# A change to a kernel

A Trainium2 kernel in raw Bass. Each change is traced through the code before it is run; then its result is given, and at the end why.

## The inputs

From the reference program:

~~~python
D_MODEL = 1024
BATCH = 1
SEQ = 512
DEPTH = 2
DEC_BATCH = 1
DEC_SEQ = 32
PAST_LEN = 128
CHUNK = 64
N_EVEN = (DEPTH + 1) // 2
N_ODD = DEPTH // 2
ALPHA = (2 * DEPTH) ** 0.25
BETA = (8 * DEPTH) ** -0.25
LN_EPS = 1e-5
D_MIX = D_MODEL
GLA_HEADS = 4
GLA_DV = D_MIX // 2 // GLA_HEADS
GLA_DK = GLA_DV // 2
GLA_GATE_RANK = 16
GLA_GATE_TAU = 16.0
POOL_GROUPS = 4
POOL_WIDTH = D_MIX // 2
POOL_CH = POOL_WIDTH // POOL_GROUPS
POOL_WINDOWS = (2, 4, 8, 16)
POOL_HIST = 15
D_IN_EVEN = 2 * GLA_HEADS * GLA_DK + 2 * GLA_HEADS * GLA_DV + GLA_GATE_RANK + POOL_WIDTH
MLA_HEADS = 8
MLA_NOPE = 64
MLA_ROPE = 32
MLA_V = 64
MLA_Q_RANK = 256
MLA_KV_RANK = 128
ROPE_THETA = 10000.0
ATTN_Q_BLOCK = 128
MLA_SCALE = (MLA_NOPE + MLA_ROPE) ** -0.5
GMLP_GROUPS = 4
GMLP_WIDTH = D_MIX - MLA_HEADS * MLA_V
GMLP_CH = GMLP_WIDTH // GMLP_GROUPS
GMLP_CHUNK = 128
D_IN_ODD = MLA_Q_RANK + MLA_KV_RANK + MLA_ROPE + 2 * GMLP_WIDTH
N_GROUPS = 4
EXPERTS_PER_GROUP = 8
TOP_K = 2
~~~

The reference program's inputs, by name, type and shape:

~~~text
x_prompt: float32 [1, 512, 1024]
x_sample: float32 [1, 32, 1024]
state_gla: float32 [1, 1, 4, 64, 128]
state_pool: float32 [1, 1, 15, 512]
cache_mla_ckv: float32 [1, 1, 128, 128]
cache_mla_kpe: float32 [1, 1, 128, 32]
w_in_even: float32 [1, 1024, 2064]
w_gate_up: float32 [1, 16, 256]
b_gate: float32 [1, 256]
gla_norm_g: float32 [1, 128]
pool_w: float32 [1, 4, 128, 128]
pool_scale: float32 [1, 512]
w_out_even: float32 [1, 1024, 1024]
w_in_odd: float32 [1, 1024, 1440]
mla_q_norm_g: float32 [1, 256]
mla_w_uq: float32 [1, 256, 768]
mla_kv_norm_g: float32 [1, 128]
mla_w_uk: float32 [1, 128, 512]
mla_w_uv: float32 [1, 128, 512]
gmlp_norm_g: float32 [1, 512]
gmlp_norm_b: float32 [1, 512]
gmlp_ws: float32 [1, 4, 128, 128]
gmlp_bs: float32 [1, 4, 128]
w_out_odd: float32 [1, 1024, 1024]
ln_mix_g: float32 [2, 1024]
ln_mix_b: float32 [2, 1024]
router_group_w: float32 [2, 1024, 4]
router_group_b: float32 [2, 4]
router_expert_w: float32 [2, 1024, 32]
router_expert_b: float32 [2, 32]
expert_w1: float32 [2, 32, 1024, 256]
expert_w3: float32 [2, 32, 1024, 256]
expert_w2: float32 [2, 32, 256, 1024]
ln_ffn_g: float32 [2, 1024]
ln_ffn_b: float32 [2, 1024]
~~~

## The kernel

This version passes the check below. Parts that the changes do not touch are left out, as marked.

~~~python
import concourse.bass as bass
from concourse import mybir
from contextlib import ExitStack
import numpy as np
F32 = mybir.dt.float32
I32 = mybir.dt.int32
U32 = mybir.dt.uint32
ALU = mybir.AluOpType
ACT = mybir.ActivationFunctionType
AX = mybir.AxisListType
P = 128
DM = 1024
KT = DM // P
SEQ, DEC, PAST = 512, 32, 128
TOK = SEQ + DEC
ROWS = [128, 128, 128, 128, 32]
NT = len(ROWS)
DEPTH = 2
ALPHA = float((2 * DEPTH) ** 0.25)
EPS = 1e-5
NE, DE = 32, 256
NG, EPG = 4, 8
# ... lines 23 to 28 left out
HALF = DM // 2
# ... lines 30 to 38 left out
def constant_table():
# ... lines 40 to 56 left out
    for w in (2, 4, 8, 16):
        inside = (i[:, None] <= i[None, :]) & (i[:, None] > i[None, :] - w)
        count = np.minimum(i[None, :] + 1, w)
        put(c, f"first{w}", inside / count - np.eye(P))
        put(c, f"window{w}", inside / w - np.eye(P))
        before = (i[:, None] - P) > (i[None, :] - w)
# ... lines 63 to 68 left out
    ang = (pos[:, None] * inv[None, :]).astype(np.float32).reshape(NT, P, 16).transpose(1, 0, 2)
    put(c, "upto", (i[:, None] <= i[None, :]) * 1.0)
    put(c, "cos", np.cos(ang).reshape(P, NT * 16))
    put(c, "sin", np.sin(ang).reshape(P, NT * 16))
    groups = {"all": ["ident"], "route": ["tri_strict", "tri_incl", "ones", "iota", "iota_slot", "valid", "assignment", "fills", "pairs", "half"],
              "rope": ["cos", "sin", "upto"]}
    groups["even"] = [n for n in c if all(n not in g for g in groups.values())]
    c = {n: c[n] for g in ("all", "route", "even", "rope") for n in groups[g]}
    at, places = 0, {}
    for g in ("all", "route", "even", "rope"):
        first = at
        for name in groups[g]:
            places[name] = (at - first, c[name].shape[1])
            at += c[name].shape[1]
        places["group " + g] = (first, at - first)
    return np.ascontiguousarray(np.concatenate(list(c.values()), 1).astype(np.float32)), places
class Constants:
    def __init__(self, nc, ctx, S, group, name):
        first, width = S.places["group " + group]
        self.places, self.tile = S.places, ctx.enter_context(nc.sbuf_tensor(name, [P, width], F32))
        self.source = S.d["constants"][:, first:first + width]
    def __call__(self, name):
        at, width = self.places[name]
        return self.tile[:, at:at + width]
class Stage(ExitStack):
    def __init__(self, nc, prefix):
        super().__init__()
        self.nc, self.prefix, self.sems = nc, prefix, []
    def sb(self, name, shape, dt=F32):
        return self.enter_context(self.nc.sbuf_tensor(self.prefix + name, shape, dt))
    def sem(self, name):
        self.sems.append(self.nc.alloc_semaphore(self.prefix + "s_" + name))
        return self.sems[-1]
    def __exit__(self, *exc):
        out = super().__exit__(*exc)
        if exc[0] is None and self.sems:
            self.nc.clear_and_free_semaphores(self.sems)
            self.nc.all_engine_barrier()
        return out
class Chain:
    def __init__(self, sem):
        self.sem, self.n = sem, 0
    def inc(self, ins):
        ins.then_inc(self.sem, 1)
        self.n += 1
        return self.n
class Norm:
    def __init__(self, nc, sb, sem, name):
        self.nc = nc
        self.g, self.b = sb(name + "_g", [P, DM]), sb(name + "_b", [P, DM])
        self.st, self.mv = sb(name + "_st", [P, 2, 12]), sb(name + "_mv", [P, 2, 2])
        self.ve, self.rstd = (sb(name + s, [P, 2]) for s in ("_ve", "_rstd"))
        self.var, self.root, self.centred, self.scaled, self.done = (sem(name + s) for s in ("_var", "_root", "_centred", "_scaled", "_done"))
        self.chain = Chain(sem(name + "_dve"))
    def link(self, dve, ins):
        dve.wait_ge(self.chain.sem, self.chain.inc(ins))
    def vector(self, dve, t, n, src, dst):
        self.statistics(dve, t, n, src)
        self.centre(dve, t, n, src)
        if t == NT - 1:
            dve.wait_ge(self.done, t)
            self.finish(dve, t, n, src, dst)
    def statistics(self, dve, t, n, src):
        V, i = self.nc.vector, t % 2
        for h in range(2):
            ins = V.bn_stats(self.st[0:n, i, 6 * h:6 * h + 6], src[0:n, h * HALF:(h + 1) * HALF])
        self.link(dve, ins)
        self.link(dve, V.bn_aggr(self.mv[0:n, i, :], self.st[0:n, i, :]))
        self.link(dve, V.tensor_scalar(self.ve[0:n, i:i + 1], self.mv[0:n, i, 1:2], EPS, None, ALU.add))
        V.reciprocal(self.ve[0:n, i:i + 1], self.ve[0:n, i:i + 1]).then_inc(self.var, 1)
    def centre(self, dve, t, n, src):
        V, i = self.nc.vector, t % 2
        V.scalar_tensor_tensor(src[0:n, :], src[0:n, :], self.mv[0:n, i, 0:1], self.g[0:n, :], ALU.subtract, ALU.mult).then_inc(self.centred, 1)
    def finish(self, dve, t, n, src, dst):
        V, i = self.nc.vector, t % 2
        dve.wait_ge(self.root, t + 1)
        dve.wait_ge(self.centred, t + 1)
        V.scalar_tensor_tensor(dst[0:n, :], src[0:n, :], self.rstd[0:n, i:i + 1], self.b[0:n, :], ALU.mult, ALU.add).then_inc(self.done, 1)
    def scalar(self, act, t, n):
        A, i = self.nc.scalar, t % 2
        act.wait_ge(self.var, t + 1)
        A.activation(self.rstd[0:n, i:i + 1], self.ve[0:n, i:i + 1], ACT.Sqrt).then_inc(self.root, 1)
    def pool(self, pool, t, n, src, dst):
        G, i = self.nc.gpsimd, t % 2
        if t < NT - 1:
            pool.wait_ge(self.root, t + 1)
            pool.wait_ge(self.centred, t + 1)
            G.tensor_scalar(src[0:n, :], src[0:n, :], self.rstd[0:n, i:i + 1], None, ALU.mult).then_inc(self.scaled, 1)
            pool.wait_ge(self.scaled, t + 1)
            G.tensor_tensor(dst[0:n, :], src[0:n, :], self.b[0:n, :], ALU.add).then_inc(self.done, 1)
class Weights(Stage):
    W13, W2 = KT * 2 * DE, 2 * DM
    def __init__(self, nc, S, layer):
        super().__init__(nc, f"w{layer}_")
        self.S, self.layer, self.more = S, layer, None
        self.in13 = [self.sem(f"in13_{j}") for j in range(2 + len(EXTRA))]
        self.in2 = [self.sem(f"in2_{j}") for j in range(2 + len(EXTRA))]
        self.place, self.turn, loads = {}, {}, [0, 0]
        for m in range(PEELED):
            self.place[m] = 2 + EXTRA.index(m) if m in EXTRA else sum(loads) % 2
            self.turn[m] = 1
            if m not in EXTRA:
                loads[self.place[m]] += 1
                self.turn[m] = loads[self.place[m]]
        self.short = PEELED // 2 - loads[0]
    def at(self, j):
        size = self.W13 + self.W2
        return self.S.shared[:, j * size:(j + 1) * size] if j < 2 else self.more[:, (j - 2) * size:(j - 1) * size]
    def w13(self, j):
        return self.at(j)[:, 0:self.W13].rearrange("p (i h k n) -> p i h k n", i=2, h=2, k=4)
    def w2(self, j):
        return self.at(j)[:, self.W13:].rearrange("p (f n) -> p f n", f=2)
    def load13(self, sp, e, j):
        for i, name in enumerate(("expert_w1", "expert_w3")):
            sp.dma_start(self.w13(j)[:, i, :, :, :], self.S.d[name][self.layer, bass.ds(e, 1), :, :].rearrange("e (h p k) n -> p (e h) k n", h=2, k=4)).then_inc(self.in13[j], 16)
    def load2(self, sp, e, j):
        sp.dma_start(self.w2(j), self.S.d["expert_w2"][self.layer, bass.ds(e, 1), :, :].rearrange("e (p f) n -> p (e f) n", f=2)).then_inc(self.in2[j], 16)
    def load_first(self, sp, places):
        for m in range(PEELED):
            if self.turn[m] == 1 and self.place[m] in places:
                self.load13(sp, m, self.place[m])
                self.load2(sp, m, self.place[m])
def out_products(T, lower, upper, t, catT, wo):
    n = ROWS[t]
    if t < 4:
        for h, bank in enumerate((lower, upper)):
            for k in range(KT):
                mm = T.matmul(bank[0:n, :], catT[:, k, 0:n], wo[:, k, h * HALF:(h + 1) * HALF], start=(k == 0), stop=(k == KT - 1))
    else:
        for k in range(KT):
            for q in range(4):
                mm = T.matmul(lower[DEC * q:DEC * (q + 1), 0:256], catT[:, k, 0:n], wo[:, k, q * 256:(q + 1) * 256], start=(k == 0), stop=(k == KT - 1))
    return mm
def residual(V, lower, upper, t, x_tok, s):
    n = ROWS[t]
    parts = [(lower[0:n, :], HALF), (upper[0:n, :], HALF)] if t < 4 else [(lower[DEC * q:DEC * (q + 1), 0:256], 256) for q in range(4)]
    for i, (y, width) in enumerate(parts):
        cols = slice(i * width, (i + 1) * width)
        ins = V.scalar_tensor_tensor(s[0:n, cols], x_tok[0:n, t, cols], ALPHA, y, ALU.mult, ALU.add)
    return ins
def even_mixer(nc, S, W):
    bank, x_tok, ident = S.bank, S.x_tok, S.ident("ident")
# ... lines 211 to 215 left out
    with Stage(nc, "m0_") as ctx:
        sb, sem = ctx.sb, ctx.sem
# ... lines 218 to 220 left out
        wo = sb("wo", [P, KT, DM])
# ... lines 222 to 253 left out
        s = sb("s", [P, DM])
        ln = Norm(nc, sb, sem, "mix")
# ... lines 256 to 269 left out
        D = S.d
        @block.sync
        def _(sp):
            sp.dma_start(x_tok[:, 0:2, :], D["x_prompt"][0, 0:256, :].rearrange("(t p) d -> p t d", p=P)).then_inc(x_in, 16)
            sp.dma_start(S.ident.tile[:], S.ident.source).then_inc(c_in, 16)
            sp.dma_start(x_tok[:, 2:4, :], D["x_prompt"][0, 256:512, :].rearrange("(t p) d -> p t d", p=P)).then_inc(x_in, 16)
            sp.dma_start(x_tok[0:DEC, 4, :], D["x_sample"][0]).then_inc(x_in, 16)
# ... lines 277 to 283 left out
            for t, dst in ((3, S.o["gla_state_prompt"]), (4, S.o["gla_state_sample"])):
                sp.wait_ge(d_st, CDONE[t + 1])
                src = state if t == 3 else state_s
                for h in range(2):
                    sp.dma_start(dst[0, 0].rearrange("(m h) k v -> h k m v", h=2)[h], src[64 * h:64 * h + 64, :, h, :]).then_inc(S.out_done, 16)
            for t in range(NT):
                sp.wait_ge(ln.done, t + 1)
                n = ROWS[t]
                sp.dma_start(S.x_rows.rearrange("(t h) c -> t (h c)", h=2)[t * P:t * P + n, :], x_tok[0:n, t, :]).then_inc(S.x_stored, 16)
            sp.wait_ge(S.out_done, 64)
        @block.scalar
        def _(act):
# ... lines 296 to 308 left out
            act.dma_start(ln.g[:], D["ln_mix_g"][0:1, :].to_broadcast([P, DM])).then_inc(small, 16)
            act.dma_start(ln.b[:], D["ln_mix_b"][0:1, :].to_broadcast([P, DM])).then_inc(small, 16)
            for i in range(2 * NT):
# ... lines 312 to 314 left out
                A.activation(xT[:, 4 * h:4 * h + 4, t * P:t * P + n], bank[i % 4][:].rearrange("p (k n) -> p k n", k=4)[:, :, 0:n], ACT.Copy).then_inc(a_xT, 1)
            act.wait_ge(p_g, 1)
            for h in range(2):
                ins = A.activation(gT[0:GR, h * 272:(h + 1) * 272], bank[4 + h][0:GR, 0:272], ACT.Copy)
            ins.then_inc(a_g, 1)
            def evacuate(t, c):
# ... lines 321 to 331 left out
                dst = (qk[0:n, t % 2, :], v[0:n, t % 2, :], r[0:n, t % 2, :], xp[0:n, t % 3, :])[c]
                src = bank[c % 2][0:n, :] if t < 4 else bank[0][DEC * c:DEC * (c + 1), :]
                A.activation(dst, src, ACT.Copy).then_inc(in_sb, 1)
            for c in range(4):
                evacuate(0, c)
            for t, n in enumerate(ROWS):
# ... lines 338 to 344 left out
                alink(A.activation(zb[0:n, :], za[0:n, :], ACT.Exp, scale=-1.0))
                A.activation(za[0:n, :], zb[0:n, :], ACT.Ln, bias=1.0).then_inc(a_gate, 1)
# ... lines 347 to 353 left out
                A.activation(e1[:, 1, :, 0:n], dm_[:, :, 0:n], ACT.Exp, scale=-1.0)
# ... lines 355 to 361 left out
                A.activation(er[0:n, :], r[0:n, t % 2, :], ACT.Exp, scale=-1.0).then_inc(a_er, 1)
                act.wait_ge(p_k2, t + 1)
                A.activation(k2t[0:n, :], bank[4][0:n, 0:256], ACT.Copy).then_inc(a_k2, 1)
# ... lines 365 to 367 left out
                A.activation(mixT[:, :, 0:n], bank[6][:].rearrange("p (g n) -> p g n", g=4)[:, :, 0:n], ACT.Copy).then_inc(a_mix, 1)
# ... lines 369 to 371 left out
                for g in range(4):
                    ins = A.activation(catT[:, 4 + g, 0:n], bank[6][:, g * P:g * P + n], ACT.Copy, scale=pscale[:, g:g + 1])
# ... lines 374 to 384 left out
                A.activation(catT[:, 0:4, 0:n], bank[6][:].rearrange("p (g n) -> p g n", g=4)[:, :, 0:n], ACT.Copy).then_inc(a_c, 1)
                ln.scalar(act, t, n)
        @block.vector
        def _(dve):
            V = nc.vector
            def link(ins):
                dve.wait_ge(dch.sem, dch.inc(ins))
# ... lines 392 to 397 left out
            for t, n in enumerate(ROWS):
                nch, w_ = NCH[t], min(64, n)
                st = state if t < 4 else state_s
# ... lines 401 to 418 left out
                for h in range(2):
                    hs = slice(64 * h, 64 * h + 64)
                    V.scalar_tensor_tensor(q1[hs, :, h, 0:n], z5[hs, 0:2, 0:n], GK ** -0.5, e1[hs, 0, :, 0:n], ALU.mult, ALU.mult)
                V.scalar_tensor_tensor(q2[:, :, 0:n], z5[:, 0:2, 0:n], GK ** -0.5, e1[:, 3, :, 0:n], ALU.mult, ALU.mult)
                V.tensor_tensor(k1[:, :, 0:n], z5[:, 2:4, 0:n], e1[:, 1, :, 0:n], ALU.mult)
                link(V.tensor_tensor(k2[:, :, 0:n], z5[:, 2:4, 0:n], e1[:, 2, :, 0:n], ALU.mult))
                dve.sem_inc(d_q, 1)
                dve.wait_ge(a_er, t + 1)
                link(V.tensor_scalar(er[0:n, :], er[0:n, :], 1.0, None, ALU.add))
                link(V.reciprocal(er[0:n, :], er[0:n, :]))
                V.tensor_tensor(r[0:n, t % 2, :], r[0:n, t % 2, :], er[0:n, :], ALU.mult).then_inc(d_r, 1)
# ... lines 430 to 433 left out
                for c in range(nch):
                    dve.wait_ge(p_sps, t + 1)
                    dve.wait_ge(p_oc, CDONE[t] + c + 1)
                    for m in range(2):
                        for h in range(2):
                            hs = slice(64 * h, 64 * h + 64)
                            ins = V.scalar_tensor_tensor(st[hs, m, h, :], st[hs, m, h, :], e1[hs, 3, m, c * 64 + w_ - 1:c * 64 + w_],
                                                         bank[5 - c][hs, (2 * m + h) * P:(2 * m + h + 1) * P], ALU.mult, ALU.add)
# ... lines 442 to 444 left out
                link(V.tensor_scalar(ssq[0:n, :], ssq[0:n, :], 1.0 / GV, EPS, ALU.mult, ALU.add))
# ... lines 446 to 449 left out
                for h in range(GH):
                    hs = slice(h * GV, (h + 1) * GV)
                    ins = V.scalar_tensor_tensor(co[0:n, hs], bank[7][0:n, hs], rs[0:n, h:h + 1], r[0:n, t % 2, hs], ALU.mult, ALU.mult)
                ins.then_inc(d_o, 1)
                if t >= 1:
                    dve.wait_ge(ln.done, t)
                dve.wait_ge(p_y, t + 1)
                link(residual(V, bank[2], bank[3], t, x_tok, s))
                dve.sem_inc(d_y, 1)
                ln.vector(dve, t, n, s, x_tok[:, t, :])
        @block.gpsimd
        def _(pool):
            G = nc.gpsimd
            pool.wait_ge(small, 176)
            for t, n in enumerate(ROWS):
                pool.wait_ge(d_r, t + 1)
                G.tensor_tensor(r[0:n, t % 2, :].rearrange("p (h v) -> p h v", h=GH), r[0:n, t % 2, :].rearrange("p (h v) -> p h v", h=GH),
                                gn[0:n, :].unsqueeze(1).to_broadcast([n, GH, GV]), ALU.mult).then_inc(g_r, 1)
                if t >= 3:
                    pool.wait_ge(in_sb, 4 * t + 4)
                    dst = S.o["pool_state_prompt"] if t == 3 else S.o["pool_state_sample"]
                    pool.dma_start(dst[0, 0], xp[n - 15:n, t % 3, :]).then_inc(S.out_pool, 16)
                ln.pool(pool, t, n, s, x_tok[:, t, :])
            pool.wait_ge(ln.done, NT)
            pool.wait_ge(S.out_pool, 32)
        @block.tensor
        def _(pe):
            T = nc.tensor
            pe.wait_ge(c_in, 16)
            for t, n in enumerate(ROWS):
                if t == 0:
                    pe.wait_ge(x_in, 48)
                for h in range(2):
# ... lines 483 to 485 left out
                    for q in range(4):
                        k = 4 * h + q
                        mm = T.transpose(bank[i % 4][:, q * P:q * P + n], x_tok[0:n, t, k * P:(k + 1) * P], ident[0:n, 0:n])
# ... lines 489 to 516 left out
            for t, n in enumerate(ROWS):
                nch, w_ = NCH[t], min(64, n)
                st = state if t < 4 else state_s
# ... lines 520 to 561 left out
                for g, win in enumerate((2, 4, 8, 16)):
                    now = C(f"first{win}" if t == 0 else f"window{win}")[0:n, 0:n]
# ... lines 564 to 568 left out
                    for i, (rows, window) in enumerate(parts):
# ... lines 570 to 575 left out
                for c in range(nch):
# ... lines 577 to 580 left out
                    for m in range(2):
                        mm = T.matmul(bank[7][c * 64:c * 64 + w_, m * 256:(m + 1) * 256], q2[:, m, c * 64:c * 64 + w_],
                                      st[:, m, :, :], start=False, stop=(c == nch - 1 and m == 1), skip_group_check=True)
# ... lines 584 to 597 left out
def odd_mixer(nc, S, W):
    bank, x_tok, ident, D = S.bank, S.x_tok, S.ident("ident"), S.d
    KEYS = SEQ + PAST + DEC
    FIRST, FW = [0, AW, AW + MW], [AW, MW, MW]
    KPOS = [0, 128, 256, 384, SEQ + PAST]
    with Stage(nc, "m1_") as ctx:
        sb = ctx.sb
# ... lines 605 to 608 left out
        with Stage(nc, "m1w_") as wc, ExitStack() as inner:
# ... lines 610 to 658 left out
            def _(sp):
                for t, n in enumerate(ROWS):
# ... lines 661 to 670 left out
            def _(act):
# ... lines 672 to 679 left out
                for dst, src in ((qg, D["mla_q_norm_g"][0:1, :].to_broadcast([P, QR])), (kg, D["mla_kv_norm_g"][0:1, :].to_broadcast([P, P])),
# ... lines 681 to 683 left out
                    act.dma_start(dst[:], src).then_inc(small, 16)
                def evacuate(t, c):
                    n, i = ROWS[t], 3 * t + c
                    act.wait_ge(p_in, i + 1)
                    src = bank[i % 2][0:n, 0:FW[c]] if t < 4 else bank[0][DEC * c:DEC * (c + 1), 0:FW[c]]
                    if c == 0:
# ... lines 690 to 692 left out
                        A.activation(lat[0:n, t % 2, :], src, ACT.Copy).then_inc(in_sb, 1)
                    elif c == 1:
                        A.activation(u[0:n, t, :], src, ACT.Gelu_apprx_tanh).then_inc(in_sb, 1)
                    else:
                        if t >= 2:
                            act.wait_ge(p_gate, t - 1)
                        A.activation(gv[0:n, t % 2, :], src, ACT.Gelu_apprx_tanh).then_inc(in_sb, 1)
# ... lines 700 to 717 left out
                for t, n in enumerate(ROWS):
# ... lines 719 to 725 left out
                    A.activation(cqT[:, :, 0:n], bank[3][:, 0:256].rearrange("p (k n) -> p k n", k=2)[:, :, 0:n], ACT.Copy)
                    A.activation(ckvT[:, KPOS[t]:KPOS[t] + n], bank[3][:, 256:256 + n], ACT.Copy).then_inc(a_cqT, 1)
# ... lines 728 to 732 left out
                    for h in range(2):
                        ins = A.activation(qr[0:n, 4 * h:4 * h + 4, :].rearrange("p h d -> p (h d)"), bank[4 + h][0:n, 0:4 * QW], ACT.Copy)
# ... lines 735 to 739 left out
                    for h in range(2):
                        ins = A.activation(qT[0:QW, 4 * h:4 * h + 4, t * P:t * P + n], bank[6 + h][0:QW, :].rearrange("p (h n) -> p h n", h=4)[:, :, 0:n], ACT.Copy)
                    ins.then_inc(a_qT, 1)
                for i in range(8):
# ... lines 744 to 747 left out
                    A.activation(kT[0:MN, 2 * pair, keys], bank[i % 4][0:MN, 0:width], ACT.Copy)
                    A.activation(kT[0:MN, 2 * pair + 1, keys], bank[i % 4][MN:P, 0:width], ACT.Copy).then_inc(a_k, 1)
            @block.vector
            def _(dve):
                V = nc.vector
                def link(ins):
                    dve.wait_ge(dch.sem, dch.inc(ins))
# ... lines 755 to 766 left out
                def statistics(t):
                    n = ROWS[t]
                    dve.wait_ge(a_ss, t + 1)
                    V.tensor_scalar(ss[0:n, t % 2, 0:1], ss[0:n, t % 2, 0:1], 1.0 / QR, EPS, ALU.mult, ALU.add)
                    link(V.tensor_scalar(ss[0:n, t % 2, 1:2], ss[0:n, t % 2, 1:2], 1.0 / P, EPS, ALU.mult, ALU.add))
# ... lines 772 to 775 left out
                    link(V.tensor_scalar(vve[0:n, :], vmv[0:n, 1:2], EPS, None, ALU.add))
                    V.reciprocal(vve[0:n, :], vve[0:n, :]).then_inc(d_vv, 1)
                def rotate(dst, x1, x2, tmp, cos, sin):
                    V.tensor_tensor(tmp[0], x1, cos, ALU.mult)
                    V.tensor_tensor(tmp[1], x2, sin, ALU.mult)
                    V.tensor_tensor(tmp[2], x1, sin, ALU.mult)
                    link(V.tensor_tensor(tmp[3], x2, cos, ALU.mult))
                    V.tensor_tensor(dst[0], tmp[0], tmp[1], ALU.subtract)
                    return V.tensor_tensor(dst[1], tmp[2], tmp[3], ALU.add)
                R2 = MR // 2
                for t, n in enumerate(ROWS):
# ... lines 787 to 792 left out
                    V.scalar_tensor_tensor(cqn[0:n, i, :], lat[0:n, i, 0:QR], rs[0:n, i, 0:1], qg[0:n, :], ALU.mult, ALU.mult)
                    V.scalar_tensor_tensor(ckvn[0:n, t, :], lat[0:n, i, QR:QR + P], rs[0:n, i, 1:2], kg[0:n, :], ALU.mult, ALU.mult).then_inc(d_n, 1)
# ... lines 795 to 798 left out
                    V.tensor_scalar(gv[0:n, i, :], gv[0:n, i, :], vmv[0:n, 0:1], vrs[0:n, :], ALU.subtract, ALU.mult).then_inc(d_vs, 1)
# ... lines 800 to 806 left out
                    for g in range(4):
                        gs = slice(g * P, (g + 1) * P)
                        ins = V.scalar_tensor_tensor(u[0:n, t, gs], bank[2][0:n, gs], bs[0:n, g:g + 1], u[0:n, t, gs], ALU.add, ALU.mult)
# ... lines 810 to 813 left out
                for i, (slot, rows) in enumerate([(t, P) for t in range(4)] + [(4, PAST), (5, DEC)]):
# ... lines 815 to 817 left out
            def _(pool):
                G = nc.gpsimd
                G.memset(qT[QW:P, :, :], 0.0).then_inc(g_zero, 1)
                G.memset(kT[QW:P, :, :], 0.0).then_inc(g_zero, 1)
                pool.wait_ge(g_zero, 2)
                pool.wait_ge(small, 128)
                for t, n in enumerate(ROWS):
                    i = t % 2
                    pool.wait_ge(d_vs, t + 1)
                    pool.wait_ge(gch.sem, gch.inc(G.tensor_tensor(gv[0:n, i, :], gv[0:n, i, :], vg[0:n, :], ALU.mult)))
                    G.tensor_tensor(gv[0:n, i, :], gv[0:n, i, :], vb[0:n, :], ALU.add).then_inc(g_vn, 1)
                pool.wait_ge(g_vn, NT)
            @block.tensor
            def _(pe):
# ... lines 832 to 862 left out
                for t, n in enumerate(ROWS):
# ... lines 864 to 912 left out
                for i, (at, rows) in enumerate([(0, P), (128, P), (256, P), (384, P), (SEQ, PAST), (SEQ + PAST, DEC)]):
# ... lines 914 to 916 left out
        with Stage(nc, "m1a_") as ac:
            ab, sem = ac.sb, ac.sem
            wo = ab("wo", [P, KT, DM])
# ... lines 920 to 926 left out
            catT, s = free[:, 0:KT * P].rearrange("p (k n) -> p k n", k=KT), free[:, KT * P:KT * P + DM]
            ln = Norm(nc, ab, sem, "mix")
# ... lines 929 to 933 left out
            KB = [[(k, k * P, P) for k in range(t + 1)] for t in range(4)] + [[(4, SEQ, PAST), (5, SEQ + PAST, DEC)]]
# ... lines 935 to 943 left out
            def _(sp):
                sp.dma_start(ln.g[:], D["ln_mix_g"][1:2, :].to_broadcast([P, DM])).then_inc(ln_in, 16)
                sp.dma_start(ln.b[:], D["ln_mix_b"][1:2, :].to_broadcast([P, DM])).then_inc(ln_in, 16)
                sp.dma_start(wo[:], D["w_out_odd"][0].rearrange("(k p) n -> p k n", p=P)).then_inc(wo_in, 16)
                W.load_first(sp, range(2))
                for t, n in enumerate(ROWS):
                    sp.wait_ge(ln.done, t + 1)
                    sp.dma_start(S.x_rows.rearrange("(t h) c -> t (h c)", h=2)[t * P:t * P + n, :], x_tok[0:n, t, :]).then_inc(S.x_stored, 16)
            @block.tensor
            def _(pe):
                T = nc.tensor
                def scores(i):
                    t, h = items[i]
                    n, first = ROWS[t], KB[t][0][1]
                    if i >= 3:
                        pe.wait_ge(a_p, i - 2)
                    T.matmul(bank[i % 3][0:n, 0:WIDTH[t]], qT[:, h, t * P:t * P + n], kT[:, h, first:first + WIDTH[t]], start=True, stop=True).then_inc(p_s, 1)
                def turn(i):
# ... lines 962 to 966 left out
                    for b, (_, at, rows) in enumerate(KB[t]):
# ... lines 968 to 970 left out
                def weigh(pair):
                    t, h = items[2 * pair]
                    n = ROWS[t]
                    pe.wait_ge(d_pT, 2 * pair + 2)
                    if h == 0 and t >= 1:
                        pe.wait_ge(a_o, t)
                    for b, (slot, _, rows) in enumerate(KB[t]):
                        for e in range(2):
                            mm = T.matmul(bank[5][MV * e:MV * (e + 1), h // 2 * P:h // 2 * P + n], val[0:rows, slot, (h + e) * MV:(h + e + 1) * MV],
                                          pT[0:rows, (2 * pair + e) % 4, b, 0:n], start=(h == 0 and b == 0), stop=(h == MH - 2 and b == len(KB[t]) - 1),
                                          skip_group_check=True)
                    mm.then_inc(p_o, 1)
# ... lines 983 to 997 left out
                for i in range(N_ITEMS):
                    if i + 2 < N_ITEMS:
                        scores(i + 2)
                    if i >= 2 and i % 2 == 0:
                        weigh(i // 2 - 1)
# ... lines 1003 to 1005 left out
                weigh(N_ITEMS // 2 - 1)
                output(NT - 1)
            @block.scalar
            def _(act):
                A = nc.scalar
                def heads(t):
# ... lines 1012 to 1015 left out
                    A.activation(catT[:, 0:4, 0:n], bank[5][:].rearrange("p (k n) -> p k n", k=4)[:, :, 0:n], ACT.Copy).then_inc(a_o, 1)
                def gated(t):
                    n = ROWS[t]
                    act.wait_ge(p_c, t + 1)
                    A.activation(catT[:, 4:8, 0:n], bank[6][:].rearrange("p (k n) -> p k n", k=4)[:, :, 0:n], ACT.Copy).then_inc(a_c, 1)
                for i, (t, h) in enumerate(items):
# ... lines 1022 to 1026 left out
                    A.activation(pr[0:n, i % 3, 0:WIDTH[t]], bank[i % 3][0:n, 0:WIDTH[t]], ACT.Exp, bias=nb[0:n, i % 3:i % 3 + 1], scale=SCALE,
# ... lines 1028 to 1032 left out
                    if tile_before(i, LN_AT + 1) is not None:
                        ln.scalar(act, t - 1, ROWS[t - 1])
                heads(NT - 1)
                gated(NT - 1)
                ln.scalar(act, NT - 1, DEC)
            @block.vector
            def _(dve):
                V = nc.vector
                def link(ins):
                    dve.wait_ge(dch.sem, dch.inc(ins))
                def maximum(i):
# ... lines 1044 to 1051 left out
                    V.tensor_scalar(nb[0:n, j:j + 1], mx[0:n, j:j + 1], -SCALE, None, ALU.mult).then_inc(d_nb, 1)
# ... lines 1053 to 1067 left out
                def output(t):
                    n = ROWS[t]
                    dve.wait_ge(p_y, t + 1)
                    if t >= 1:
                        dve.wait_ge(ln.done, t)
                    link(residual(V, bank[6], bank[7], t, x_tok, s))
# ... lines 1074 to 1077 left out
                for i in range(N_ITEMS):
# ... lines 1079 to 1086 left out
                    if tile_before(i, LN_AT) is not None:
                        ln.statistics(dve, t - 1, ROWS[t - 1], s)
                    if tile_before(i, LN_AT + 1) is not None:
                        if t == 1:
                            dve.wait_ge(ln_in, 32)
                        ln.centre(dve, t - 1, ROWS[t - 1], s)
                    if tile_before(i, LN_AT + 3) is not None:
                        ln.finish(dve, t - 1, ROWS[t - 1], s, x_tok[:, t - 1, :])
                output(NT - 1)
                ln.vector(dve, NT - 1, DEC, s, x_tok[:, NT - 1, :])
            @block.gpsimd
            def _(pool):
                for i, (t, h) in enumerate(items):
# ... lines 1100 to 1103 left out
                    nc.gpsimd.tensor_scalar(diag[0:n, j, 0:n], ident[0:n, 0:n], den[0:n, j:j + 1], None, ALU.mult).then_inc(g_diag, 1)
                pool.wait_ge(ln.done, NT)
def moe(nc, S, W):
    bank, x_tok, ident, gates = S.bank, S.x_tok, S.ident("ident"), S.gates
    layer, place, turn = W.layer, W.place, W.turn
    L = f"l{layer}_"
    with Stage(nc, L) as ctx:
        sb = ctx.sb
# ... lines 1112 to 1115 left out
        with Stage(nc, L) as rc:
# ... lines 1117 to 1120 left out
            bias = rb("r_b", [P, NG + NE])
# ... lines 1122 to 1171 left out
            def _(sp):
# ... lines 1173 to 1175 left out
                sp.dma_start(bias[:, 0:NG], S.d["router_group_b"][layer:layer + 1, :].to_broadcast([P, NG])).then_inc(w_in, 16)
                sp.dma_start(bias[:, NG:], S.d["router_expert_b"][layer:layer + 1, :].to_broadcast([P, NE])).then_inc(w_in, 16)
                W.load_first(sp, range(2, 2 + len(EXTRA)))
            @block.tensor
            def _(pe):
                for t, n in enumerate(ROWS):
                    for h in range(2):
# ... lines 1183 to 1185 left out
                        for q in range(4):
                            k = 4 * h + q
                            mm = nc.tensor.transpose(bank[i % 4][:, q * P:q * P + n], x_tok[0:n, t, k * P:(k + 1) * P], ident[0:n, 0:n])
# ... lines 1189 to 1197 left out
                for t, n in enumerate(ROWS):
# ... lines 1199 to 1215 left out
            def _(act):
                for i in range(2 * NT):
# ... lines 1218 to 1220 left out
                    nc.scalar.activation(xT[:, 4 * h:4 * h + 4, t * P:t * P + n],
                                         bank[i % 4][:].rearrange("p (k n) -> p k n", k=4)[:, :, 0:n], ACT.Copy).then_inc(a_xT, 1)
# ... lines 1223 to 1226 left out
            def _(dve):
                V = nc.vector
                def link(ins):
                    dve.wait_ge(dch.sem, dch.inc(ins))
# ... lines 1231 to 1237 left out
                V.tensor_tensor(lg[:, 0:4, :], bank[6][:, 0:144].rearrange("p (t n) -> p t n", t=4),
                                bias[:].unsqueeze(1).to_broadcast([P, 4, 36]), ALU.add)
                link(V.tensor_tensor(lg[0:DEC, 4, :], bank[6][0:DEC, 144:180], bias[0:DEC, :], ALU.add))
# ... lines 1241 to 1250 left out
                link(V.tensor_scalar(pen[:], pen[:], BIG, -BIG, ALU.mult, ALU.add))
                for t in range(NT):
                    ins = V.tensor_tensor(em[:, t, :].rearrange("p (g e) -> p g e", g=NG), lg[:, t, NG:].rearrange("p (g e) -> p g e", g=NG),
                                          pen[:, t, :].unsqueeze(2).to_broadcast([P, NG, EPG]), ALU.add)
# ... lines 1255 to 1269 left out
                for k in range(2):
                    ins = V.tensor_tensor(oh[:, :, k, :], oh[:, :, k, :], C("valid").unsqueeze(2).to_broadcast([P, NT, NE]), ALU.mult)
                link(ins)
                link(V.tensor_tensor(A[:], oh[:, :, 0, :], oh[:, :, 1, :], ALU.add))
                link(V.memset(pre[:, 0, :], 0.0))
                for t in range(NT):
                    link(V.tensor_tensor(pre[:, t + 1, :], pre[:, t, :], A[:, t, :], ALU.add))
                dve.sem_inc(d_ready, 1)
                dve.wait_ge(p_lg, 3)
                V.tensor_scalar(rden[:], ed[:], 1.0, None, ALU.add)
                link(V.reduce_sum(gp[:], ge[:], AX.X))
                link(V.tensor_tensor(rden[:], rden[:], gp[:], ALU.mult))
                link(V.reciprocal(gates[:, :, 0], rden[:]))
                link(V.tensor_tensor(gates[:, :, 1], gates[:, :, 0], ed[:], ALU.mult))
# ... lines 1284 to 1296 left out
                link(V.scalar_tensor_tensor(base[:], C("iota")[:, 0:NE], -1.0, bank[2][:, 0:NE], ALU.mult, ALU.add))
                link(V.scalar_tensor_tensor(later, blk[:], float(NE - 1), base[:].unsqueeze(1).to_broadcast([P, NT, NE]), ALU.add, ALU.add))
                link(V.scalar_tensor_tensor(blk[:], blk[:], 1.0, later, ALU.is_ge, ALU.mult))
                link(V.tensor_tensor(blk[:], blk[:], C("iota")[:, 0:NE].unsqueeze(1).to_broadcast([P, NT, NE]), ALU.add))
                for src, dst in ((blk, bsel), (pos, psel)):
                    for k in range(2):
                        ins = V.tensor_tensor(prod[:, :, k, :], oh[:, :, k, :], src[:], ALU.mult)
                    link(ins)
                    link(V.reduce_sum(dst[:].rearrange("p (t k) -> p t k", k=2), prod[:], AX.X))
# ... lines 1306 to 1309 left out
                V.tensor_tensor(val, ohb, C("assignment").unsqueeze(2).to_broadcast([P, 2 * NT, MAXB]), ALU.mult).then_inc(d_ready, 1)
# ... lines 1311 to 1316 left out
                V.tensor_scalar(meta[:, MAXB:MAXB + 1], nb1[:], 2.0, float(NE - 4), ALU.mult, ALU.add)
# ... lines 1318 to 1320 left out
                V.tensor_scalar(vf[:], bank[5][:, 0:MAXB], -1.0, None, ALU.add)
                link(V.tensor_scalar(pad[:], bank[5][:, 0:MAXB], 0.5, 131072.0, ALU.is_lt, ALU.mult))
                link(V.tensor_tensor(vf[:], vf[:], pad[:], ALU.add))
# ... lines 1324 to 1326 left out
                V.tensor_scalar(gidx[:, 0:MAXB], gf[:], C("half"), None, ALU.add)
                link(V.tensor_scalar(vf[:], vf[:], 2.0, None, ALU.mult))
                link(V.tensor_scalar(sidx[:, 0:MAXB], vf[:], C("half"), None, ALU.add))
        with Stage(nc, L) as ec:
# ... lines 1331 to 1348 left out
            def _(sp):
# ... lines 1350 to 1359 left out
                def next_load(b, j, done):
                    sp.wait_ge(h_ps, done)
                    e = sp.value_load(meta[0:1, bass.ds(b + j, 1)], min_val=0, max_val=NE - 1)
                    W.load13(sp, e, j)
                    sp.wait_ge(y_ps, done)
# ... lines 1365 to 1372 left out
            def _(pool):
# ... lines 1374 to 1389 left out
                def scatter(b, j, first=False):
                    m = b + j
                    if not first:
# ... lines 1393 to 1405 left out
                scatter(0, 0, first=True)
                gather(4, 0)
                scatter(0, 1, first=True)
# ... lines 1409 to 1481 left out
            def _(act):
                tail = act.value_load(meta[0:1, MAXB:MAXB + 1], min_val=NE - 4, max_val=MAXB - 4)
                def x_copy(b, j):
                    act.wait_ge(xT_ps, b + j + 3)
                    nc.scalar.activation(xTs[:, j, :, :].rearrange("p k n -> p (k n)"), bank[j][:], ACT.Copy).then_inc(xT_sb, 1)
                def hidden(b, j):
                    m = b + j
                    act.wait_ge(h_ps, m + 1)
                    nc.scalar.activation(up[:, j, :], bank[2 + j][SLOTS:P, :], ACT.Copy).then_inc(h_up, 1)
# ... lines 1491 to 1495 left out
                with act.Fori(0, tail + 2, 2) as b:
                    hidden(b, 1)
                    x_copy(b + 2, 0)
                    hidden(b + 2, 0)
                    x_copy(b + 2, 1)
                hidden(tail + 2, 1)
            @block.vector
            def _(dve):
                tail = dve.value_load(meta[0:1, MAXB:MAXB + 1], min_val=NE - 4, max_val=MAXB - 4)
                nc.vector.memset(hsum[:, 0, 0:1], 0.0).then_inc(h_sum, 2)
                nc.vector.memset(ysb[:, 0, 0:1], 0.0).then_inc(y_sb, 2)
                dve.wait_ge(h_sum, 2)
                dve.wait_ge(y_sb, 2)
                def hidden(b, j):
                    m = b + j
                    dve.wait_ge(h_up, m + 1)
                    nc.vector.tensor_tensor(hsum[:, j, :], bank[2 + j][0:SLOTS, :], up[:, j, :], ALU.add).then_inc(h_sum, 1)
                    dve.wait_ge(h_sil, m + 1)
                    nc.vector.tensor_tensor(hid[:, j, :], sil[:, j, :], hsum[:, j, DE:2 * DE], ALU.mult).then_inc(hid_sb, 1)
                def hid_copy(b, j):
                    dve.wait_ge(hT_ps, b + j + 1)
                    nc.vector.tensor_copy(hidT[:, j, :, :].rearrange("p f n -> p (f n)"), bank[4 + j][:, 0:P]).then_inc(hT_sb, 1)
                def y_copy(b, j, first=False):
                    dve.wait_ge(y_ps, b + j + 1)
                    if not first:
                        dve.wait_ge(y_out[j], b * 8)
                    nc.vector.tensor_copy(ysb[:, j, :], bank[6 + j][:]).then_inc(y_sb, 1)
                def pair(b, first=False):
                    hid_copy(b, 0)
                    hidden(b, 1)
                    y_copy(b, 0, first)
                    hid_copy(b, 1)
                    hidden(b + 2, 0)
                    y_copy(b, 1, first)
                hidden(0, 0)
                pair(0, first=True)
                with dve.Fori(2, tail + 2, 2) as b:
                    pair(b)
                hid_copy(tail + 2, 0)
                hidden(tail + 2, 1)
                y_copy(tail + 2, 0)
                hid_copy(tail + 2, 1)
                y_copy(tail + 2, 1)
def combine(nc, S, layer, turned=None):
    bank, x_tok, ident, gates = S.bank, S.x_tok, S.ident("ident"), S.gates
# ... lines 1541 to 1547 stand in the diff
        block = cc.enter_context(nc.Block(no_gpsimd_drain=True))
        @block.sync
        def _(sp):
            for t, n in enumerate(ROWS):
                if t >= 3:
                    sp.wait_ge(summed, t - 2)
                sp.dma_start(yin[0:n, t % 3, :, :], S.y_pairs[t * P:t * P + n, :, :]).then_inc(y_in[t % 3], 16)
                if t == 0:
                    sp.dma_start(ln.g[:], S.d["ln_ffn_g"][layer:layer + 1, :].to_broadcast([P, DM])).then_inc(ln_w, 16)
                    sp.dma_start(ln.b[:], S.d["ln_ffn_b"][layer:layer + 1, :].to_broadcast([P, DM])).then_inc(ln_w, 16)
            if turned:
                turned[1](sp)
            if layer == DEPTH - 1:
                for t, n in enumerate(ROWS):
                    sp.wait_ge(ln.done, t + 1)
                    dst = S.o["y_prompt"][0, t * P:t * P + n, :] if t < 4 else S.o["y_sample"][0, :, :]
                    sp.dma_start(dst, x_tok[0:n, t, :]).then_inc(S.out_done, 16)
# ... lines 1565 to 1610 stand in the diff
            if turned:
                for t, n in enumerate(ROWS):
                    pe.wait_ge(ln.done, t + 1)
                    for h in range(2):
                        i = 2 * t + h
                        if i >= 4:
                            pe.wait_ge(a_xT, i - 3)
                        for q in range(4):
                            k = 4 * h + q
                            mm = nc.tensor.transpose(bank[i % 4][:, q * P:q * P + n], x_tok[0:n, t, k * P:(k + 1) * P], ident[0:n, 0:n])
                        mm.then_inc(p_xT, 1)
def stream_step(nc, d, o, places):
    with ExitStack() as ctx:
        S = State()
        S.d, S.o, S.places = d, o, places
        S.x_tok = ctx.enter_context(nc.sbuf_tensor("x_tok", [P, NT, DM], F32))
        S.ident = Constants(nc, ctx, S, "all", "ident")
        S.bank = [ctx.enter_context(nc.psum_tensor(f"bank{i}", [P, 512], F32)) for i in range(8)]
        S.shared = ctx.enter_context(nc.sbuf_tensor("shared", [P, max(4 * KT * 512, 2 * (Weights.W13 + Weights.W2) + KT * TOK)], F32))
        S.gates = ctx.enter_context(nc.sbuf_tensor("gates", [P, NT, 2], F32))
        S.out_done = ctx.enter_context(nc.semaphore("out_done"))
        S.x_stored = ctx.enter_context(nc.semaphore("x_stored"))
        S.out_pool = ctx.enter_context(nc.semaphore("out_pool"))
        S.x_rows = nc.dram_tensor("x_rows", [2 * TOK, HALF], F32, kind="Internal").ap()
        S.y_rows = nc.dram_tensor("y_rows", [4 * TOK, HALF], F32, kind="Internal").ap()
        S.y_pairs = S.y_rows.rearrange("(t k h) c -> t k (h c)", k=2, h=2)
        S.OUT_ODD = 16 * (4 + 2 * NT + 1)
        with Weights(nc, S, 0) as W:
            even_mixer(nc, S, W)
            moe(nc, S, W)
        with Weights(nc, S, 1) as W:
            odd_mixer(nc, S, W)
            moe(nc, S, W)
            combine(nc, S, 1)
        with nc.Block(no_gpsimd_drain=True) as block:
            @block.sync
            def _(sp):
                sp.wait_ge(S.out_done, S.OUT_ODD + 16 * NT)
                sp.wait_ge(S.out_pool, 32)
class State:
    pass
_OUTS = [("y_prompt", (1, SEQ, DM)), ("y_sample", (1, DEC, DM)),
         ("gla_state_prompt", (1, 1, GH, GK, GV)), ("gla_state_sample", (1, 1, GH, GK, GV)),
         ("pool_state_prompt", (1, 1, 15, 512)), ("pool_state_sample", (1, 1, 15, 512)),
         ("mla_ckv_prompt", (1, 1, SEQ, P)), ("mla_ckv_sample", (1, 1, DEC, P)),
# ... lines 1656 to 1677 left out
~~~

## The check

Each version is built for the chip and then run in the instruction-level simulator with its race detector on. The run must end, and the outputs must be finite and agree with the reference within bounds. A version can fail by a data race, a semaphore race, a deadlock, NaN or inf, wrong values, a read of memory that it has not written, or a refusal by the build. The simulator fills memory that was never written with NaN and refuses most reads of bytes that still belong to an earlier tile.

## Change 1, to the kernel above

~~~diff
--- before.py
+++ after.py
@@ -1541,7 +1541,7 @@
     with Stage(nc, f"c{layer}_") as cc:
         cb, cs = cc.sb, cc.sem
         yin = cb("y", [P, 3, 2, DM])
-        s = cb("s", [P, 2, DM])
+        s = cb("s", [P, NT, DM])
         ln = Norm(nc, cb, cs, "ffn")
         y_in = [cs(f"y_in{j}") for j in range(3)]
         ln_w, summed, first, p_xT, a_xT = cs("ln_w"), cs("summed"), cs("first"), cs("p_xT"), cs("a_xT")
@@ -1565,46 +1565,38 @@
         @block.scalar
         def _(act):
             A = nc.scalar
-            def weigh(t):
-                n = ROWS[t]
-                act.wait_ge(y_in[t % 3], 16 * (t // 3 + 1))
-                if t >= 2:
-                    act.wait_ge(ln.done, t - 1)
-                A.activation(s[0:n, t % 2, :], yin[0:n, t % 3, 0, :], ACT.Copy, scale=gates[0:n, t, 0:1]).then_inc(first, 1)
             def turn(t):
                 n = ROWS[t]
                 for h in range(2):
                     act.wait_ge(p_xT, 2 * t + h + 1)
                     A.activation(turned[0][:, 4 * h:4 * h + 4, t * P:t * P + n],
                                  bank[(2 * t + h) % 4][:].rearrange("p (k n) -> p k n", k=4)[:, :, 0:n], ACT.Copy).then_inc(a_xT, 1)
-            weigh(0)
-            weigh(1)
+            for t, n in enumerate(ROWS):
+                A.activation(s[0:n, t, :], x_tok[0:n, t, :], ACT.Copy, scale=ALPHA).then_inc(first, 1)
             for t, n in enumerate(ROWS):
                 ln.scalar(act, t, n)
                 if turned and t >= 1:
                     turn(t - 1)
-                if t + 2 < NT:
-                    weigh(t + 2)
             if turned:
                 turn(NT - 1)
         @block.vector
         def _(dve):
             V = nc.vector
             for t, n in enumerate(ROWS):
-                src = s[0:n, t % 2, :]
+                src = s[0:n, t, :]
                 dve.wait_ge(y_in[t % 3], 16 * (t // 3 + 1))
                 dve.wait_ge(first, t + 1)
-                ln.link(dve, V.scalar_tensor_tensor(src, yin[0:n, t % 3, 1, :], gates[0:n, t, 1:2], src, ALU.mult, ALU.add))
+                for k in range(2):
+                    ln.link(dve, V.scalar_tensor_tensor(src, yin[0:n, t % 3, k, :], gates[0:n, t, k:k + 1], src, ALU.mult, ALU.add))
                 dve.sem_inc(summed, 1)
-                ln.link(dve, V.scalar_tensor_tensor(src, x_tok[0:n, t, :], ALPHA, src, ALU.mult, ALU.add))
                 if t == 0:
                     dve.wait_ge(ln_w, 32)
-                ln.vector(dve, t, n, s[:, t % 2, :], x_tok[:, t, :])
+                ln.vector(dve, t, n, s[:, t, :], x_tok[:, t, :])
         @block.gpsimd
         def _(pool):
             pool.wait_ge(ln_w, 32)
             for t, n in enumerate(ROWS):
-                ln.pool(pool, t, n, s[:, t % 2, :], x_tok[:, t, :])
+                ln.pool(pool, t, n, s[:, t, :], x_tok[:, t, :])
             pool.wait_ge(ln.done, NT)
         @block.tensor
         def _(pe):
~~~

### Trace

1. The diff, hunk by hunk.
- Hunk 1: `s` grows from `[P, 2, DM]` to `[P, NT, DM]` in stage `c{layer}_`.
- Hunk 2, scalar: `weigh` goes, with its waits on `y_in` and `ln.done`. A new loop writes `s[0:n, t, :]` from `x_tok[0:n, t, :]` scaled by `ALPHA` and increments `first`.
- Hunk 2, vector: `src` is slot `t`. Two linked `scalar_tensor_tensor` read `yin[..., k, :]` and `gates[..., k:k + 1]` for k = 0, 1. The `ALPHA` instruction goes. `summed` is incremented after both.
- Hunk 2, gpsimd: `ln.pool` takes `s[:, t, :]`.

2. Space. `s` goes from 2·1024·4 = 8192 to 5·1024·4 = 20480 bytes per partition, 12288 more. Does the stage still fit?
- `x_tok` is 20480.
- `shared`: W13 = 8·2·256 = 4096, W2 = 2048, so 2·6144 + 8·544 = 16640 elements against 16384, giving 66560 bytes.
- `yin` is 3·2·1024·4 = 24576, `ln.g` and `ln.b` 8192, the small Norm tiles 128, `gates` 40, and `ident` 512 if it is 128 wide.
- With `s` the sum is 140968 bytes.
The Trainium skill, page "SBUF — State Buffer", puts the usable part near 208 KiB per partition, which leaves about 72000 bytes. The allocation of `W.more` is left out, and so is any second call of `combine` with `turned`, so the total cannot be completed. The printed part is far from the limit.

3. The new ScalarE read of `x_tok`. Who writes those bytes before it? The mixers' `ln.finish` and `ln.pool` write `x_tok[:, t, :]` in earlier stages, and the loads write it before that. Each `Stage.__exit__` ends with `self.nc.all_engine_barrier()` when it holds semaphores, as the stage with `Norm(nc, ab, sem, "mix")` does. The printed `moe` lines only read `x_tok`. For t = 4 the read covers rows 0:32, which are the rows `finish` wrote with n = 32. The five activations carry no wait and need none for data from before the barrier.

4. Write after read on `x_tok`. Can the norm overwrite `x_tok[t]` before ScalarE has read it?
- For t = 0..3 the writer is `G.tensor_tensor(dst[0:n, :], ...)`, behind `pool.wait_ge(self.centred, t + 1)`.
- `centred` is incremented by `centre`, which the vector engine issues after `dve.wait_ge(first, t + 1)`.
- `first` is attached to the activation by `then_inc`. The Trainium skill, page "PSUM — Partial Sum Buffer", states that such updates fire on completion and that the ScalarE queue is strict FIFO. All increments come from that one engine, so value t + 1 means activations 0..t are finished.
- For t = 4, `finish` runs on the vector engine, after `dve.wait_ge(first, 5)`.
That chain orders the read of each tile before its overwrite.

5. The slots of `s`, and the removed waits. `act.wait_ge(ln.done, t - 1)` guarded reuse of slot `t % 2`. Slots are now 0, 1, 2, 3, 4, each written once by ScalarE at byte offsets 0, 4096, 8192, 12288 and 16384, so there is no reuse left to guard. `act.wait_ge(y_in[...])` guarded ScalarE's read of `yin`, and ScalarE no longer reads it. Within a slot the order is activation, `first`, k = 0, link, k = 1, link, `bn_stats`, then `centre`, then, in slots 0 to 3, Pool's in-place multiply behind `root` and `centred`.

6. Did the removed `ln.done` wait also guard the two-slot tiles `mv`, `ve`, `rstd`? In the passing code `weigh(t + 2)` waited for `ln.done >= t + 1` and came before `ln.scalar(act, t + 1, n)`, and the vector engine's tile t + 2 waited on `first >= t + 3`. Tile t + 2's statistics and root therefore came after Pool had finished tile t. Now all five `first` increments come with no wait, so that path is gone. Each tile is taken in turn.

7. `mv[t % 2]`. It is written by `bn_aggr` and read by the `EPS` add and by `centre`, all on the vector engine. `centre(0)` is followed by tile 1's linked instructions before tile 2's `bn_aggr` writes slot 0. With the in-order queue and those link waits, the write comes after the read.

8. `ve[t % 2]`. The vector engine writes it with `V.tensor_scalar(self.ve[0:n, i:i + 1], ...)`, and ScalarE reads it in `A.activation(self.rstd[...], self.ve[...], ACT.Sqrt)`. For tile 2 the write to slot 0 must follow the Sqrt of tile 0. The vector engine's waits up to that point, over tiles 0 to 2, are:
- `y_in[0]`, `y_in[1]` and `y_in[2]`, each `>= 16`, from loads with no preceding wait;
- `first >= 3`, met by activations issued before any Sqrt;
- `ln_w >= 32` and its own chain.
`root` is waited on by the vector engine only in `finish`, at t = 4. Nothing orders the Sqrt of tile 0, which reads `ve[0:128, 0:1]`, before tile 2's write of the same bytes. Tile 3 against the Sqrt of tile 1 repeats this: `y_in[0] >= 32` rests on `summed >= 1`, a vector increment.

9. `rstd[t % 2]`. ScalarE writes slot 0 for tile 2 after `act.wait_ge(self.var, 3)` only. Pool reads slot 0 for tile 0 in `G.tensor_scalar(src, src, self.rstd[0:n, i:i + 1], ...)` and increments `scaled`, on which only Pool waits. `var >= 3` comes from the vector engine, which waits on `done` only at t = 4. In the printed call `combine(nc, S, 1)`, `turned` is None, so ScalarE has no `p_xT` wait either. This write after read is also unordered. With `turned` set, `turn(0)` waits on `p_xT`, behind `ln.done >= 1`, before the Sqrt of tile 2. That would close this pair but not the pair in step 8.

10. `yin` reuse. The load for t = 3 waits for `summed >= 1` and the load for t = 4 for `summed >= 2`. `dve.sem_inc(summed, 1)` follows both links, so both halves of the slot have been read. `y_in[0]` reaches 32 only after that point, which keeps the wait for 16 unambiguous.

11. Progress. ScalarE's first loop is free, the vector engine waits on loads and `first`, Sqrt waits on `var`, Pool waits on `root` and `centred`, and `done` reaches 4 before `finish(4)` makes it 5. No cycle forms.

12. Values and operands. `s` becomes ALPHA·x + g0·y0 + g1·y1, the same sum in another order. Copy with an fp32 immediate scale from SBUF to SBUF fits out = func(scale·in + bias), as the Trainium skill, page "ScalarE: Activation LUTs", states. All vector inputs start at partition 0.

13. Weighing. Space, legality, progress and arithmetic close. Two cross-engine write-after-read pairs lose their only ordering with the `ln.done` wait in `weigh`. First comes the vector write of `ve` slot 0 for tile 2 against the Sqrt read of tile 0, then the ScalarE write of `rstd` slot 0 against Pool's read. The lack of ordering holds on every schedule, although the timing may often leave the values right. The forecast is that the race detector reports a data race on `ve` at tile 2 of `combine`.

Verdict before the run: it fails with a data race (chance of passing: 6 in 100).

### Result

The version failed with a data race.

~~~text
RaceCondition: Single-core race (core 0)
WRITE(c0_ffn_ve) without proper synchronization with prior op READ(c0_ffn_ve) which is Activation instruction #262, but this WRITE is only synchronized with Activation instructions through #259.
Prior Instruction I-2792 : ACT Activation wait:S[c0_s_ffn_var]>=1 out=[dt.float32@c0_ffn_rstd_set:[[2, 128], [1, 1]]] in=[dt.float32@c0_ffn_ve_set:[[2, 128], [1, 1]], 0, 1, 0] func=ActivationFunctionType.Sqrt  update:S[c0_s_ffn_root]++1
Current Instruction I-2868 : DVE TensorScalarPtr wait:S[c0_s_ffn_dve]>=14 out=[dt.float32@c0_ffn_ve_set:[[2, 128], [1, 1]]] in=[dt.float32@c0_ffn_mv_set+1:[[4, 128], [1, 1]], 0.00001] op0=AluOpType.add reverse0=False op1=AluOpType.bypass reverse1=False apply_transpose=False is_tensor_scalar_addr=False is_scalar_tensor_tensor=False is_tensor_tensor_scan=False negate_second_output=False  update:S[c0_s_ffn_dve]++1
~~~

## Trying a fix

Step 8 found it, here in the `c0_` call: the write is tile 2's `EPS` add after link 14, #262 is tile 0's Sqrt, and `first >= 3` reaches only #259. One `ln.done` wait before each tile's statistics also closes step 9.

~~~diff
--- before.py
+++ after.py
@@ -1592,4 +1592,6 @@
                 if t == 0:
                     dve.wait_ge(ln_w, 32)
+                if t >= 2:
+                    dve.wait_ge(ln.done, t - 1)
                 ln.vector(dve, t, n, s[:, t, :], x_tok[:, t, :])
         @block.gpsimd
~~~

`done >= t - 1` means Pool has finished tile t - 2, behind that tile's Sqrt, so writing `ve` is ordered. ScalarE's next `rstd` write follows through `var`. Tiles 2, 3 and 4 wait for counts 1, 2 and 3, all from earlier tiles that need nothing from the waiting one, so no cycle forms. Space is unchanged. The left-out call with `turned` is the remaining risk; it looks small. Chance of passing: 93 in 100.

The patched version passed the check.

The pass confirms that waiting for Pool's tile t - 2 clears the race reported in the left-out `c0_` call, and the check finds none in the printed call either; the patched version was not run on a chip. The patch cures both slot reuses, though the `rstd` half was not run alone. It gives up letting statistics run more than one tile ahead of Pool, while the sums in the five slots still may. `root >= t - 1` there would suffice for `ve`, with `scaled >= t - 1` on ScalarE for `rstd`, by the code; neither was run. That the left-out call sets `turned` is likely, not shown.

## Why change 1 failed

Engines run in parallel and synchronize only through semaphores, so unordered access to the same memory is a real hazard. Before the change, `weigh(t + 2)` stood after tile t's Sqrt in ScalarE's queue and waited for Pool to finish that tile, so its `first` increment carried both orders.

On a chip a late Sqrt would read tile 2's value for tile 0; how often is not run.

The trace in hindsight. One clause was false: step 13 calls the `ln.done` wait in `weigh` the only ordering of both pairs, but the `ve` pair was also ordered by `weigh(2)` standing after tile 0's Sqrt in the ScalarE queue, so `first >= 3` covered that read with or without the wait. With `turned` set, `turn(0)` orders the `rstd` pair before and after the change, as step 9 says, so that pair is lost only where `turned` is None. Step 6 found the ordering lost with `weigh`, and step 8 decided the case. The 140968 bytes of step 2 recount correctly, and the build raised no space refusal.

The race came in stage `c0_`, a call of `combine` that is left out; step 8 holds with or without `turned`. Steps 2 and 3 rested partly on left-out lines: the `W.more` allocation, the `moe` body and that call site. The `rstd` race of step 9 in `combine(nc, S, 1)` follows from the code, but the failing run stopped earlier and did not show it.

To carry over. When a change drops a wait, or moves the instruction behind it, list every other tile with reused slots, such as a norm's statistics, whose reuse was ordered through that wait or through the place of a moved instruction in its engine's queue. For each, find the path of semaphores and queue order from the slot's last readers, on whichever engine, to its next writer.
